# A change to a kernel

A Trainium2 kernel in raw Bass. Each change is traced through the code before it is run; then its result is given, and at the end why.

## The inputs

From the reference program:

~~~python
D_MODEL = 1024
BATCH = 1
SEQ = 256
DEPTH = 1
GRID_W = 64
CTX_LEN = 256
N_Q_HEADS = 8
N_KV_HEADS = 2
HEAD_DIM = 64
GROUP = N_Q_HEADS // N_KV_HEADS
ATTN_DIM = N_Q_HEADS * HEAD_DIM
KV_DIM = N_KV_HEADS * HEAD_DIM
CONV_DIM = D_MODEL - ATTN_DIM
MIX_DIM = ATTN_DIM + CONV_DIM
CONV_K = 3
OFF_K = ATTN_DIM
OFF_V = OFF_K + KV_DIM
OFF_B = OFF_V + KV_DIM
OFF_C = OFF_B + CONV_DIM
OFF_U = OFF_C + CONV_DIM
MIX_IN_DIM = OFF_U + CONV_DIM
D_FF = 2816
N_MOD = 9
ROPE_THETA = 10000.0
Q_BLOCK = 128
ATTN_SCALE = HEAD_DIM ** -0.5
EPS = 1e-6
A_GROUPS = 4
A_GROUP_DIM = 128
A_WIDTH = A_GROUPS * A_GROUP_DIM
CHUNK = 128
N_HEADS = 4
HEAD_DIM_2 = 128
B_WIDTH = N_HEADS * HEAD_DIM_2
KV_LATENT = 256
ROT_DIM = HEAD_DIM_2 // 4
IDX_HEADS = 4
IDX_DIM = 64
IDX_ROT = IDX_DIM // 4
TOPK_MAX = 256
ROPE_THETA_2 = 500000.0
N_BRANCHES = 2
PEER_HEADS = 8
PEER_KEY_DIM = 256
PEER_HALF = PEER_KEY_DIM // 2
N_KEYS = 128
N_EXPERTS = N_KEYS * N_KEYS
PEER_TOPK = 16
PEER_BLOCK = 128
def setup_inputs(seed=0):
    out = dict(first_inputs(seed))
    for name, value in second_inputs(seed + 1).items():
        if name != "x":
            out[name + "_2"] = value
    return out
def setup_inputs(seed=0):
    import zlib
    import numpy as np
    out = dict(_drawn_inputs(seed))
    spreads = {}
    factors = {'norm_ffn1': 3.909,
     'q_norm': 5.591,
     'k_norm': 5.942,
     'attn_out_norm': 3.184,
     'conv_out_norm': 3.26,
     'norm_ffn2': 3.898,
     'norm1_g_2': 2.845,
     'v_norm_g_2': 26.821,
     'v_norm_b_2': 25.757,
     'kv_norm_g_2': 8.0,
     'q_norm_g_2': 8.0,
     'k_norm_g_2': 8.0,
     'norm2_g_2': 37.784,
     'spatial_b_2': 3.754}
    for name, (base, spread) in spreads.items():
        noise = np.random.default_rng([zlib.crc32(name.encode()), seed]).standard_normal(out[name].shape)
        drawn = base * np.exp(spread * noise) if base else spread * noise
        out[name] = __import__('jax').numpy.asarray(drawn.astype(out[name].dtype))
    for name, factor in factors.items():
        out[name] = (out[name] * factor).astype(out[name].dtype)
    return out
~~~

## The kernel

This version passes the check below. Parts that the changes do not touch are left out, as marked.

~~~python
from contextlib import ExitStack
import numpy as np
import concourse.bass as bass
from concourse import mybir
F32 = mybir.dt.float32
U32 = mybir.dt.uint32
I32 = mybir.dt.int32
ALU = mybir.AluOpType
ACT = mybir.ActivationFunctionType
AX = mybir.AxisListType.X
EPS = 1e-6
BIG = 1e30
NS = 8
NSP = 4
AHEAD = 3
FR = mybir.dt.float32r
CV = {}
CVN = 0
for _n, _w in [("c2", 16), ("b_ada", 72), ("g_ffn1", 8), ("g_mix", 8), ("g_ffn2", 8), ("g_fin", 8),
               ("g_n1", 8), ("g_n2", 8), ("qn", 1), ("kn", 1), ("conv", 12), ("aon", 4), ("con", 4),
               ("kvn", 2), ("qn2", 1), ("kn2", 1)]:
    CV[_n] = (CVN, CVN + _w)
    CVN += _w
KC = {}
KCN = 0
for _n, _w in [("ident", 128), ("ones", 128), ("blk", 128), ("perm1", 128), ("perm2", 128), ("perm3", 128),
               ("cos1", 256), ("sin1", 256), ("cap", 512), ("iota", 16), ("inv2", 1), ("inv3", 1)]:
    KC[_n] = (KCN, KCN + _w)
    KCN += _w
class Queue:
    def __init__(self, sem):
        self.sem, self.count, self.items, self.seen = sem, 0, [], {}
    def wait(self, *tokens):
        for t in tokens:
            if t is None:
                continue
            if isinstance(t, list):
                self.wait(*t)
                continue
            sem, value = t
            if self.seen.get(sem.name, 0) >= value:
                continue
            self.seen[sem.name] = value
            self.items.append(lambda e, s=sem, v=value: e.wait_ge(s, v))
    def do(self, fn, *tokens):
        self.wait(*tokens)
        self.count += 1
        self.items.append(lambda e: fn(e).then_inc(self.sem, 1))
        return (self.sem, self.count)
    def quiet(self, fn, *tokens):
        self.wait(*tokens)
        self.items.append(fn)
    def dma(self, dst, src, sem, *tokens):
        self.wait(*tokens)
        self.items.append(lambda e: e.dma_start(dst, src).then_inc(sem, 16))
    def run(self, eng):
        for f in self.items:
            f(eng)
def program(nc, T, out, dbg=None):
    ctx = ExitStack()
    with ctx:
        def sb(name, shape, dt=F32):
            return ctx.enter_context(nc.sbuf_tensor(name, shape, dt))
        def sem(name):
            return ctx.enter_context(nc.semaphore(name))
        pe, dv, ac, po, sp = (Queue(sem("q_" + n)) for n in ("pe", "dve", "act", "pool", "sp"))
        psum = [ctx.enter_context(nc.psum_tensor(f"ps{i}", [128, 512], F32)) for i in range(8)]
        ring = sb("ring", [128, NS, 1024])
        with ExitStack() as once:
            WR, HR, AR = (once.enter_context(nc.sbuf_tensor(n, [128, w], FR))
                          for n, w in (("WR", 8192), ("HR", 8192), ("AR", 11264)))
        WF, HF, AA = (sb(n, [128, w]) for n, w in (("WF", 8192), ("HF", 8192), ("AF", 11264)))
        WS = WR[:, :].rearrange("p (s h c) -> p s h c", s=NSP, h=2)
        Hs = HR[:, :].rearrange("p (h k t) -> p h k t", h=2, k=8)
        XT = sb("XT", [128, 8, 512])
        AB = sb("AB", [128, 6144])
        F = sb("F", [128, 3, 512])
        cv = sb("cv", [128, CVN])
        kc = sb("kc", [128, KCN])
        sqf = sb("sq", [128, 1024])
        Rf = sb("R", [128, 1024])
        M = sb("M", [128, 72, 2])
# ... lines 83 to 88 left out
        def C(n):
            return cv[:, CV[n][0]:CV[n][1]]
        def K(n):
            return kc[:, KC[n][0]:KC[n][1]]
        free = {i: None for i in range(8)}
        turn = [0, [0, 1, 2, 3, 4, 5]]
        held = set()
        def bank():
            while True:
                b = turn[1][turn[0] % len(turn[1])]
                turn[0] += 1
                if b not in held:
                    return b
        s_w = [sem(f"w{i}") for i in range(NS)]
# ... lines 103 to 106 left out
        def fetch(src, n_cols, *first):
            n = len(raw_free)
            dst = ring[:, n % NS, 0:n_cols]
            sp.dma(dst, src, s_w[n % NS], raw_free[n - NS] if n >= NS else None, *first)
            raw_free.append(None)
            return dst, (s_w[n % NS], 16 * (n // NS + 1)), n
        def load(src, nk, nc_):
            dst, t, n = fetch(src, nk * nc_)
            return dst.rearrange("p (k c) -> p k c", k=nk), t, n
        def load_split(src, nk, nc_):
            cols = nk * nc_
            dst, (ws, wv), n = fetch(src, cols)
            m = len(hooks)
            hook = ([], [])
            hooks.append(hook)
            ac.items.append(lambda e: [f(e) for f in hook[0]])
            dv.items.append(lambda e: [f(e) for f in hook[1]])
            at = hooks[max(0, m - AHEAD)]
            hi, lo = WS[:, m % NSP, 0, 0:cols], WS[:, m % NSP, 1, 0:cols]
            gone = ws_free[m - NSP] if m >= NSP else None
            at[0].append(lambda e: e.wait_ge(ws, wv))
            if gone:
                at[0].append(lambda e: e.wait_ge(*gone))
            at[0].append(lambda e: e.copy(hi, dst).then_inc(s_hi, 1))
            at[1].append(lambda e: e.wait_ge(s_hi, m + 1))
            at[1].append(lambda e: e.tensor_tensor(lo, dst, hi.bitcast(F32), ALU.subtract).then_inc(s_lo, 1))
            raw_free[n] = (s_lo, m + 1)
            ws_free.append(None)
            return [v.rearrange("p (k c) -> p k c", k=nk) for v in (hi, lo)], (s_lo, m + 1), m
        def mm3(o, l, r, first, last, *tokens, mark=False):
            for i, (a, b_) in enumerate(((0, 0), (0, 1), (1, 0))):
                f = (lambda e, i=i, a=a, b_=b_: e.matmul(o, l[a], r[b_], start=(first and i == 0),
                                                        stop=(last and i == 2)))
                if (last or mark) and i == 2:
                    return pe.do(f, *tokens)
                pe.quiet(f, *tokens)
        def group(o, pairs, *tokens):
            n = len(pairs)
            for i, (l, r) in enumerate(pairs):
                f = (lambda e, l=l, r=r, i=i: e.matmul(o, l, r, start=(i == 0), stop=(i == n - 1)))
                if i == n - 1:
                    t = pe.do(f, *tokens)
                else:
                    pe.quiet(f, *tokens)
            return t
        def group3(o, ls, rs, *tokens):
            n = len(ls)
            for i in range(n):
                t = mm3(o, ls[i], rs[i], i == 0, i == n - 1, *tokens)
            return t
        def parts(dst, src, *tokens):
            t = dv.do(lambda e: e.tensor_copy(dst[0], src), *tokens)
            return dv.do(lambda e: e.tensor_tensor(dst[1], src, dst[0].bitcast(F32), ALU.subtract), t)
        def Hp(k, a, b_):
            return (Hs[:, 0, k, a:b_], Hs[:, 1, k, a:b_])
        s_c = sem("s_c")
        ncst = [0]
        def const(dst, src):
            sp.dma(dst, src, s_c)
            ncst[0] += 16
        s_x = [sem("s_x0"), sem("s_x1")]
        s_sb = sem("s_sb")
        const(cv[:, :], T["cvec"])
        const(K("ones"), T["kcst"][:, KC["ones"][0]:KC["ones"][1]])
        c_in = (s_c, 32)
        sbc = AB[:, 0:2048].rearrange("p (s k) -> p s k", s=2)
        junk = AB[:, 2048:3072]
        for i, n in enumerate(("c", "cctx")):
            sp.dma(sbc[:, i, :], T[n].partition_broadcast(128), s_sb)
        for k in range(0, 8, 4):
            sp.dma(XT[:, k:k + 4, :], T["xT"][:, k:k + 4, :], s_x[k // 4])
        x_in = [(s_x[0], 16), (s_x[1], 16)]
        s_c2 = sem("s_c2")
        s_c3 = sem("s_c3")
        k_in = (s_c3, 32)
        def const_rest():
            sp.dma(kc[:, 0:KC["ones"][0]], T["kcst"][:, 0:KC["ones"][0]], s_c3)
            sp.dma(kc[:, KC["ones"][1]:KCN], T["kcst"][:, KC["ones"][1]:KCN], s_c3)
            for i, n in enumerate(("vg", "vb", "bs")):
                sp.dma(bc[:, i, :], T[n].partition_broadcast(128), s_c2)
            sp.dma(wsp, T["wsp"], s_c2)
            sp.dma(posi, T["pos"].partition_broadcast(128), s_c2)
        bc = AB[:, 4096:5632].rearrange("p (i c) -> p i c", i=3)
        wsp = AB[:, 5632:6144]
        posi = AB[:, 3328:3584].bitcast(I32)
        c2_in = (s_c2, 80)
        t_sc = ac.do(lambda e: e.activation(sc2[:, :], C("c2"), ACT.Silu), c_in)
        t_sb = ac.do(lambda e: e.activation(AB[:, 0:2048], AB[:, 0:2048], ACT.Silu), (s_sb, 32))
        scv = sc2[:, :].rearrange("p (k s) -> p k s", k=8)
        m_tok = {}
        ada = [2 * 8]
        BA = C("b_ada")
        def ada_dve(idx, j):
            i = 8 * idx + j
            n = 2 if idx < 5 else 1
            dst, tw, s_ = fetch(T["w_adaT"][i], 1024)
            for q in range(n):
                o = dst if q == n - 1 else junk
                t = dv.do(lambda e, q=q, o=o: e.tensor_tensor_reduce(
                    o, dst, sbc[:, q, :], 1.0, 0.0, ALU.mult, ALU.add, Mr[:, i, q:q + 1]), tw, t_sb,
                    t_junk[0] if o is junk else None)
                if o is junk:
                    t_junk[0] = t
            raw_free[s_] = t
            return t
        def ada_tiles(n):
            for _ in range(n):
                i = ada[0]
                if i == 72:
                    return
                ada[0] += 1
                idx, j = divmod(i, 8)
                t = ada_dve(idx, j)
                if j == 7:
                    n_ = 2 if idx < 5 else 1
                    bb = BA[:, 8 * idx:8 * idx + 8].unsqueeze(2).broadcast_to([128, 8, n_])
                    m_tok[idx] = tok_ada[0] = dv.do(lambda e, idx=idx, n_=n_, bb=bb: e.tensor_tensor(
                        M[:, 8 * idx:8 * idx + 8, 0:n_], Mr[:, 8 * idx:8 * idx + 8, 0:n_], bb, ALU.add), t, c_in)
        tok_ada = [None]
        t_junk = [None]
        def ada_pe(j):
            b = 6 + j % 2
            for q, idx in enumerate((1, 0)):
                w, tw, s_ = load(T["w_ada"][8 * idx + j], 8, 128)
                raw_free[s_] = t = group(psum[b][:, 2 * q:2 * q + 2],
                                         [(w[:, k, :], scv[:, k, :]) for k in range(8)], tw, t_sc, free[b])
            for q, idx in enumerate((1, 0)):
                free[b] = dv.do(lambda e, q=q, idx=idx: e.tensor_scalar(
                    M[:, 8 * idx + j, :], psum[b][:, 2 * q:2 * q + 2], BA[:, 8 * idx + j:8 * idx + j + 1], None,
                    ALU.add), t, c_in)
            return free[b]
        def ada_pair(j):
            for idx in (1, 0):
                t = ada_dve(idx, j)
                t = dv.do(lambda e, idx=idx: e.tensor_scalar(
                    M[:, 8 * idx + j, :], Mr[:, 8 * idx + j, :], BA[:, 8 * idx + j:8 * idx + j + 1], None,
                    ALU.add), t, c_in)
            return t
        sqt = [None] * 4
        nsq = [0]
        nR = [0]
        kept = set()
        def half(n, N):
            w = N // 256
            while True:
                n[0] += n[0] % w
                q = n[0] % 4
                n[0] += w
                if n is nR or not kept.intersection(range(q, q + w)):
                    return q, w
        class Squares:
            def __init__(self, N, n, lhs="ones"):
                self.N, self.n, self.lhs, self.i = N, n, lhs, 0
            def add(self, src, tok_, scale=1.0, via=None, gone=None):
                N = self.N
                if self.i == 0:
                    self.q, self.w = half(nsq, N)
                    kept.update(range(self.q, self.q + self.w))
                    self.sum = sqf[:, 256 * self.q:256 * (self.q + self.w)]
                    self.ta = ac.do(lambda e: e.activation(self.sum, src, ACT.Square, scale=scale), tok_,
                                    sqt[self.q:self.q + self.w], c_in)
                else:
                    if via is None:
                        q, w = half(nsq, N)
                        via, gone = sqf[:, 256 * q:256 * (q + w)], sqt[q:q + w]
                    else:
                        q = None
                    ta = ac.do(lambda e: e.activation(via, src, ACT.Square, scale=scale), tok_, gone, c_in)
                    self.ta = po.do(lambda e: e.tensor_tensor(self.sum, self.sum, via, ALU.add), ta, self.ta)
                    if q is not None:
                        sqt[q:q + w] = [self.ta] * w
                self.i += 1
                return self.ta
            def flush(self):
                self.b = b = bank()
                self.t = pe.do(lambda e: e.matmul(psum[b][:, 0:self.N], K(self.lhs), self.sum, start=True,
                                                  stop=True), self.ta, free[b], c_in, self.lhs != "ones" and k_in or None)
                sqt[self.q:self.q + self.w] = [self.t] * self.w
                kept.difference_update(range(self.q, self.q + self.w))
            def root(self, inv, mul=None):
                assert self.i == self.n
                self.flush()
                q, w = half(nR, self.N)
                r = Rf[:, 256 * q:256 * (q + w)]
                src = psum[self.b][:, 0:self.N]
                if mul is None:
                    t1 = dv.do(lambda e: e.tensor_scalar(r, src, inv, EPS, ALU.mult, ALU.add), self.t)
                    free[self.b] = t1
                else:
                    t1 = dv.do(lambda e: e.scalar_tensor_tensor(out=r, in0=src, scalar=inv, in1=mul[0],
                                                                op0=ALU.mult, op1=ALU.mult), self.t, mul[1])
                    free[self.b] = t1
                    t1 = dv.do(lambda e: e.tensor_scalar(r, r, EPS, None, ALU.add), t1)
                t2 = dv.do(lambda e: e.reciprocal(r, r), t1)
                t3 = ac.do(lambda e: e.activation(r, r, ACT.Sqrt), t2)
                return r, t3
        def rms(srcs, N, inv, toks, lhs="ones"):
            a = Squares(N, len(srcs), lhs)
            for s, t in zip(srcs, toks):
                a.add(s, t)
            return a.root(inv)
        ft = [None, None, None]
        nf = [0]
        def modulated(gain, ishift, N, toks, ht_free, root=None):
            for i in (ishift, ishift + 1):
                while i not in m_tok:
                    ada_tiles(1)
            ns = N // 256
            sh, scl = M[:, 8 * ishift:8 * ishift + 8, :], M[:, 8 * ishift + 8:8 * ishift + 16, :]
            tc = dv.do(lambda e: e.scalar_tensor_tensor(
                out=co[:, :, 0:ns], in0=scl[:, :, 0:ns], scalar=1.0,
                in1=C(gain).unsqueeze(2).broadcast_to([128, 8, ns]), op0=ALU.add, op1=ALU.mult),
                m_tok[ishift + 1], m_tok[ishift], c_in)
            r, tr = root() if root else rms([XT[:, k, 0:N] for k in range(8)], N, 1.0 / 1024, toks)
            done, late = [], None
            def rest(k, f, td):
                done.append(parts(Hp(k, 0, N), F[:, f, 0:N], td, ht_free))
                ft[f] = done[-1]
            for k in range(8):
                f = nf[0] % 3
                nf[0] += 1
                for s in range(N // 256):
                    a = slice(256 * s, 256 * s + 256)
                    td = dv.do(lambda e, k=k, s=s, a=a, f=f: e.scalar_tensor_tensor(
                        out=F[:, f, a], in0=XT[:, k, a], scalar=co[:, k, s:s + 1], in1=r[:, a],
                        op0=ALU.mult, op1=ALU.mult), tc, tr, toks[k], ft[f])
                    td = ac.do(lambda e, k=k, s=s, a=a, f=f: e.activation(
                        F[:, f, a], F[:, f, a], ACT.Identity, bias=sh[:, k, s:s + 1]), td)
                if late:
                    rest(*late)
                late = (k, f, td)
            rest(*late)
            return done
        def scaled(gain, srcs, N, toks, rr, dst, *ws):
            r, tr = rr
            return [dv.do(lambda e, k=k: e.scalar_tensor_tensor(
                out=dst(k), in0=srcs[k], scalar=C(gain)[:, k:k + 1], in1=r, op0=ALU.mult, op1=ALU.mult),
                tr, toks[k], *ws) for k in range(len(srcs))]
        def plain(gain, srcs, N, toks, inv, dst, *ws, lhs="ones"):
            return scaled(gain, srcs, N, toks, rms(srcs, N, inv, toks, lhs), dst, *ws)
        def scaled_parts(gain, srcs, N, toks, rr, dst, *ws):
            r, tr = rr
            done = []
            for k in range(len(srcs)):
                f = nf[0] % 3
                nf[0] += 1
                td = dv.do(lambda e, k=k, f=f: e.scalar_tensor_tensor(
                    out=F[:, f, 0:N], in0=srcs[k], scalar=C(gain)[:, k:k + 1], in1=r, op0=ALU.mult,
                    op1=ALU.mult), tr, toks[k], ft[f])
                done.append(parts(dst(k), F[:, f, 0:N], td, *ws))
                ft[f] = done[-1]
            return done
        def project(wsrc, rhs, N, toks, *ws):
            b = bank()
            nk = len(rhs)
            at = 0
            while at < nk:
                n = min(8, nk - at)
                (wh, wl), tw, m = load_split(wsrc[:, at * 128:(at + n) * 128], n, 128)
                for k in range(n):
                    i = at + k
                    t = mm3(psum[b][:, 0:N], (wh[:, k, :], wl[:, k, :]), rhs[i], i == 0, i == nk - 1,
                            tw, free[b], toks[i], *ws, mark=(k == n - 1))
                ws_free[m] = t
                at += n
            return b, t
        sgt = [None, None]
        def ffn(win, wout, N, gain, im, toks, act_free, ht_free, more=(0, 0), root=None, after=None):
            h = root if isinstance(root, list) else modulated(gain, im, N, toks, ht_free, root)
            rounds = [range(0, 22)] if N == 256 else [range(0, 11), range(11, 22)]
            nj = len(rounds[0])
            Ar = AR[:, :].rearrange("p (h k t) -> p h k t", h=2, k=nj)
            tm, new = None, [None] * 8
            for rn, js in enumerate(rounds):
                at = []
                for i, j in enumerate(js):
                    b1, t1 = project(T[win][j], [Hp(k, 0, N) for k in range(8)], N, h)
                    b2, t2 = project(T[win][22 + j], [Hp(k, 0, N) for k in range(8)], N, h)
                    q = j % 2
                    ta = ac.do(lambda e, q=q, b1=b1: e.activation(sg[:, q, 0:N], psum[b1][:, 0:N], ACT.Silu),
                               t1, sgt[q])
                    free[b1] = ta
                    td = dv.do(lambda e, q=q, b2=b2: e.tensor_tensor(
                        sg[:, q, 0:N], sg[:, q, 0:N], psum[b2][:, 0:N], ALU.mult), ta, t2)
                    free[b2] = td
                    sgt[q] = td = parts((Ar[:, 0, i, :], Ar[:, 1, i, :]), sg[:, q, 0:N], td, act_free)
                    at.append(td)
                    ada_tiles(more[0])
                while im + 2 not in m_tok:
                    ada_tiles(1)
                if tm is None:
                    ns = N // 256
                    tm = dv.do(lambda e: e.tensor_scalar(
                        m2h[:, :, 0:ns], M[:, 8 * im + 16:8 * im + 24, 0:ns], 0.5, None, ALU.mult), m_tok[im + 2])
                for d in range(8):
                    b, t = project(T[wout][d][:, 128 * js[0]:128 * js[0] + 128 * nj],
                                   [(Ar[:, 0, k, :], Ar[:, 1, k, :]) for k in range(nj)], N, at)
                    for s in range(N // 256):
                        a = slice(256 * s, 256 * s + 256)
                        td = dv.do(lambda e, d=d, s=s, a=a, b=b: e.scalar_tensor_tensor(
                            out=XT[:, d, a], in0=psum[b][:, a], scalar=m2h[:, d, s:s + 1], in1=XT[:, d, a],
                            op0=ALU.mult, op1=ALU.add), t, tm, new[d])
                    free[b] = td
                    new[d] = td
                    ada_tiles(more[1])
                    if after and rn == len(rounds) - 1:
                        after(d, td)
                act_free = t
            return new, t
        def copy_out(eng, dst, b, src, *tokens):
            if eng is ac:
                t = ac.do(lambda e: e.copy(dst, src), *tokens)
            else:
                t = dv.do(lambda e: e.tensor_copy(dst, src), *tokens)
            free[b] = t
            return t
        dumps = []
        def dump(name, ap, *toks):
            if dbg is not None and name in dbg:
                dumps.append((dbg[name], ap))
                s = sem("dbg_" + name)
                po.dma(dbg[name], ap, s, *toks)
                for q_ in (dv, ac):
                    q_.wait((s, 16))
        acc = []
        a = Squares(512, 8)
        for k in range(8):
            f = k % 3
            ta = a.add(XT[:, k, :], x_in[k // 4], via=F[:, f, :], gone=ft[f])
            ft[f] = ta if k else None
        h1 = [None] * 8
        pend_ = []
        def first_h(j, tm):
            t = dv.do(lambda e: e.scalar_tensor_tensor(
                out=co[:, j, :], in0=M[:, 8 + j, :], scalar=1.0, in1=C("g_ffn1")[:, j:j + 1].broadcast_to([128, 2]),
                op0=ALU.add, op1=ALU.mult), tm)
            f = nf[0] % 3
            nf[0] += 1
            for s in range(2):
                c_ = slice(256 * s, 256 * s + 256)
                td = dv.do(lambda e, s=s, c_=c_: e.scalar_tensor_tensor(
                    out=F[:, f, c_], in0=XT[:, j, c_], scalar=co[:, j, s:s + 1], in1=r1_[:, c_],
                    op0=ALU.mult, op1=ALU.mult), t, tr1, ft[f])
                td = ac.do(lambda e, s=s, c_=c_: e.activation(
                    F[:, f, c_], F[:, f, c_], ACT.Identity, bias=M[:, j, s:s + 1]), td)
            if pend_:
                rest_(*pend_.pop())
            pend_.append((j, f, td))
        def rest_(j, f, td):
            h1[j] = ft[f] = parts(Hp(j, 0, 512), F[:, f, :], td)
        td5 = ada_pair(5)
        td6 = ada_pair(6)
        r1_, tr1 = a.root(1.0 / 1024)
        tp = [ada_pe(0)]
        td7 = ada_pair(7)
        for j, tm in ((0, tp[0]), (5, td5), (6, td6)):
            first_h(j, tm)
        for j in range(1, 5):
            tp.append(ada_pe(j))
            first_h(j, tp[j])
            if j == 2:
                first_h(7, td7)
        rest_(*pend_.pop())
        const_rest()
        def follow(N, n_acc=1):
            def f(d, td):
                if d == 0:
                    acc[:] = [Squares(N, 8) for _ in range(n_acc)]
                acc[0].add(XT[:, d, 0:N], td)
                if n_acc == 2:
                    acc[1].add(XT[:, d, 0:N], td, scale=C("g_fin")[:, d:d + 1])
            return f
        x, t_pe = ffn("f1i", "f1o", 512, "g_ffn1", 0, [x_in] * 8, None, None, more=(2, 1), root=h1,
                      after=follow(512))
        assert ada[0] == 72
        dump("x1", XT[:, :, :], x)
        h = modulated("g_mix", 3, 512, x, t_pe, root=lambda: acc[0].root(1.0 / 1024))
        todo = []
        def fill(n=1):
            for _ in range(n):
                if todo:
                    todo.pop(0)()
        def together(*gens, each=1):
            gens = list(gens)
            while gens:
                for g in list(gens):
                    try:
                        next(g)
                    except StopIteration:
                        gens.remove(g)
                fill(each)
# ... lines 498 to 508 left out
        PT = AB[:, 0:2048].rearrange("p (j k q) -> p j k q", j=2, k=2 * 2)
        def MX(k):
            return Hp(k, 256, 512)
        aa_free = t_pe
        tok = {}
        H256 = [Hp(k, 0, 256) for k in range(8)]
        H512 = [Hp(k, 0, 512) for k in range(8)]
        def natural(src, dst, ntok, h):
            (wh, wl), tw, m = load_split(src, 8, 128)
            b = bank()
            for i in range(ntok):
                t = group3(psum[b][:, 128 * i:128 * i + 128],
                           [Hp(k, 128 * i, 128 * i + 128) for k in range(8)],
                           [(wh[:, k, :], wl[:, k, :]) for k in range(8)], tw, free[b], h)
            ws_free[m] = t
            return b, t
# ... lines 525 to 534 left out
        def conv_tile(j, which):
            def f():
                b, t = project(T["mi"][7 + j + 4 * which], H256, 256, h)
                tok["ht"] = t
                if which == 0:
                    tok["gb", j] = copy_out(ac, gb[:, j, :], b, psum[b][:, 0:256], t, aa_free)
                elif which == 1:
                    tok["gc", j] = copy_out(ac, gc[:, j, :], b, psum[b][:, 0:256], t, aa_free)
                else:
                    free[b] = tok["p", j] = dv.do(lambda e: e.tensor_tensor(
                        pz[:, j, 1:257], gc[:, j, :], psum[b][:, 0:256], ALU.mult), t, tok["gc", j], tz)
            return f
        for j in range(4):
            for which in (1, 2, 0):
                todo.append(conv_tile(j, which))
        def rope(dst, src, tin, perm, cos, sin, ti, *ws):
            b = bank()
            tmp = tmp_at[0]
            tp = pe.do(lambda e: e.matmul(psum[b][:, 0:256], K(perm), src, start=True, stop=True), tin, free[b], k_in)
            t1 = dv.do(lambda e: e.tensor_tensor(tmp[:, ti, :], psum[b][:, 0:256], sin, ALU.mult), tp, *ws)
            free[b] = t1
            t2 = dv.do(lambda e: e.tensor_tensor(dst, src, cos, ALU.mult), tp, t1)
            return dv.do(lambda e: e.tensor_tensor(dst, dst, tmp[:, ti, :], ALU.add), t2)
        def head_norm(key, X, gain, N, inv, lhs, rot, ti):
            a = Squares(N, 1, lhs)
            a.add(X, tok[key])
            yield
            rr = a.root(inv)
            yield
            (t,) = scaled(gain, [X], N, [tok[key]], rr, lambda k: X)
            yield
            X_ = X[:, 0:256]
            tok[key] = rope(X_, X_, t, *rot, ti)
# ... lines 568 to 570 left out
        together(head_norm(("q", 1), qT[:, 1, :], "qn", 256, 1.0 / 64, "blk", rot1, 0),
                 head_norm(("k", 1), kT[:, 1, :], "kn", 512, 1.0 / 64, "blk", rot1, 1))
        def softmax_rows(Sap, Pap, n, scale, *toks):
            c = 4 * (n % 8)
            m, nm, su, ri = (small[:, c + i:c + i + 1] for i in range(4))
            t1 = dv.do(lambda e: e.reduce_max(m, Sap, AX), *toks)
            t2 = dv.do(lambda e: e.tensor_scalar(nm, m, -scale, None, ALU.mult), t1)
            t3 = ac.do(lambda e: e.activation(Pap, Sap, ACT.Exp, bias=nm, scale=scale, accum_out=su), t2, *toks)
            t4 = dv.do(lambda e: e.reciprocal(ri, su), t3)
            t5 = dv.do(lambda e: e.tensor_scalar(Pap, Pap, ri, None, ALU.mult), t4)
            return t5, t3
# ... lines 582 to 584 left out
        def attention(heads, score, nk, P_, PT_, values, finish):
            items = [(hd, i) for hd in heads for i in range(2)]
            state = {}
            def front(n):
                hd, i = items[n]
                q = n_sm[0] % 4
                state[n] = (q, score(hd, i, P_[:, q, :], n_sm[0], p_use[q]))
                n_sm[0] += 1
            def back(n):
                hd, i = items[n]
                q, tp = state[n]
                b = bank()
                for k in range(nk):
                    t = pe.do(lambda e, k=k: e.transpose(
                        psum[b][:, 128 * k:128 * k + 128], P_[:, q, 128 * k:128 * k + 128], K("ident")),
                        tp, free[b])
                p_use[q] = t
                state["c", hd, i] = copy_out(
                    ac, PT_[:, hd % 2, :, 128 * i:128 * i + 128], b,
                    psum[b][:, 0:128 * nk].rearrange("p (k q) -> p k q", k=nk), t, pt_use[hd % 2])
            def pv(hd):
                pt_use[hd % 2] = values(hd, [state["c", hd, 0], state["c", hd, 1]])
                finish(hd, pt_use[hd % 2])
            N_ = len(items)
            for n in range(N_ + 3):
                if n < N_:
                    front(n)
                if 2 <= n < N_ + 2:
                    back(n - 2)
                if n >= 4 and n % 2 == 0:
                    pv(items[n - 4][0])
                if n == N_ + 2 and N_ % 2 == 0:
                    pass
                yield
        def score1(hd, i, P_, n, pu):
            o, j, kv = 64 * (hd % 2), hd // 2, hd // 4
            b = bank()
            t = pe.do(lambda e: e.matmul(
                psum[b][:, :], qT[o:o + 64, j, 128 * i:128 * i + 128], kT[o:o + 64, kv, :],
                start=True, stop=True), tok["q", j], tok["k", kv], free[b])
            tp, rd = softmax_rows(psum[b][:, :], P_, n, 0.125, t, pu, aa_free)
            free[b] = rd
            return tp
        bo = [None]
        def values1(hd, ts):
            o, kv = 64 * (hd % 2), hd // 4
            if hd % 2 == 0:
                bo[0] = bank()
                held.add(bo[0])
            b = bo[0]
            return group(psum[b][o:o + 64, 0:256],
                         [(vN[:, k, 64 * kv:64 * kv + 64], PT[:, hd % 2, k, :]) for k in range(4)],
                         ts, tok["v"], free[b])
        def finish1(hd, t):
            if hd % 2:
                b = bo[0]
                held.discard(b)
                tok["a", hd // 2] = copy_out(ac, aT[:, hd // 2, :], b, psum[b][:, 0:256], t)
# ... lines 643 to 646 left out
        def conv(j):
            t = dv.do(lambda e: e.tensor_scalar(cs[:, j, :], pz[:, j, 0:256], cvw[:, 3 * j:3 * j + 1], None,
                                                ALU.mult), tok["p", j])
            yield
            for i in (1, 2):
                t = dv.do(lambda e, i=i: e.scalar_tensor_tensor(
                    out=cs[:, j, :], in0=pz[:, j, i:i + 256], scalar=cvw[:, 3 * j + i:3 * j + i + 1],
                    in1=cs[:, j, :], op0=ALU.mult, op1=ALU.add), t)
            yield
            tok["c", j] = dv.do(lambda e: e.tensor_tensor(cs[:, j, :], cs[:, j, :], gb[:, j, :], ALU.mult),
                                t, tok["gb", j])
        fill(3)
        def convs():
            for j in range(4):
                while ("gb", j) not in tok:
                    fill(1)
                yield from conv(j)
# ... lines 664 to 667 left out
        for j in range(4):
            a2.add(cs[:, j, :], tok["c", j])
        r2 = a2.root(1.0 / 512)
        for j in range(4):
            a1.add(aT[:, j, :], tok["a", j])
        cb = scaled_parts("con", [cs[:, j, :] for j in range(4)], 256, [tok["c", j] for j in range(4)], r2,
                          lambda k: MX(4 + k), hx_free)
        r1 = a1.root(1.0 / 512)
        ca = scaled_parts("aon", [aT[:, j, :] for j in range(4)], 256, [tok["a", j] for j in range(4)], r1,
                          lambda k: MX(k), hx_free)
        nx = []
        fol = follow(256)
        for d in range(8):
            b, t = project(T["mo"][d], [MX(4 + k) for k in range(4)] + [MX(k) for k in range(4)], 256, cb + ca)
            free[b] = td = dv.do(lambda e, d=d, b=b: e.scalar_tensor_tensor(
                out=XT[:, d, 0:256], in0=psum[b][:, 0:256], scalar=M[:, 40 + d, 0:1], in1=XT[:, d, 0:256],
                op0=ALU.mult, op1=ALU.add), t, m_tok[5])
            nx.append(td)
            fol(d, td)
        dump("x2", XT[:, :, :], nx)
        x, t_pe = ffn("f2i", "f2o", 256, "g_ffn2", 6, nx, t, tok["ht"],
                      root=lambda: acc[0].root(1.0 / 1024), after=follow(256, 2))
        ra = acc[0].root(1.0 / 1024)
        rsq = F[:, 0, 0:256]
        t = dv.do(lambda e: e.tensor_tensor(rsq, ra[0], ra[0], ALU.mult), ra[1], ft[0])
        rb = acc[1].root(1.0 / 1024, (rsq, t))
        ft[0] = t
        xs = [XT[:, k, 0:256] for k in range(8)]
        x = scaled("g_fin", xs, 256, x, ra, lambda k: XT[:, k, 0:256])
        nf[0] = 0
        ft[0] = x[7]
        dump("x3", XT[:, :, :], x)
        h = scaled_parts("g_n1", xs, 256, x, rb, lambda k: Hp(k, 0, 256), t_pe)
        uT = AA[:, 0:1024].rearrange("p (j t) -> p j t", j=4)
        vA = AA[:, 1024:2048].rearrange("p (c d) -> p c d", c=2)
# ... lines 703 to 720 left out
        posf = AB[:, 3840:4096]
        gt = sgx = XT[:, :, 256:512]
        ya_p = [(Hs[:, 0, k, 256:512], Hs[:, 1, k, 256:512]) for k in range(4)]
        yb_p = [(Hs[:, 0, 4 + k, 256:512], Hs[:, 1, 4 + k, 256:512]) for k in range(4)]
        aa_free = t_pe
        st = small[:, 32:48]
        TWO_PI = 2 * np.pi
        C1 = 6.28125
        C2 = float(np.round((TWO_PI - C1) * 2 ** 22) / 2 ** 22)
        C3 = float(np.float32(TWO_PI - C1 - C2))
        MAGIC = 12582912.0
        PI_ = 3.1415925
        def tables():
            t0 = dv.do(lambda e: e.tensor_copy(posf, posi), c2_in)
            for i, inv in enumerate(("inv3", "inv2")):
                o = 2 - 2 * i
                sn, cn, nn = rt[:, o, :], rt[:, o + 1, :], rt[:, 4, :]
                t1 = dv.do(lambda e, inv=inv: e.tensor_scalar(ang, posf, K(inv), None, ALU.mult), t0, c_in)
                t1 = dv.do(lambda e, nn=nn: e.tensor_scalar(nn, ang, 1.0 / TWO_PI, MAGIC, ALU.mult, ALU.add), t1)
                t1 = dv.do(lambda e, nn=nn: e.tensor_scalar(nn, nn, MAGIC, None, ALU.subtract), t1)
# ... lines 741 to 752 left out
        def proj2(key, n, dst, func=None):
            def f():
                b, t = project(T["w2"][n], H256, 256, h)
                tok["ht"] = t
                if func is None:
                    tok[key] = copy_out(ac, dst, b, psum[b][:, 0:256], t, aa_free)
                else:
                    tok[key] = free[b] = ac.do(lambda e: e.activation(dst, psum[b][:, 0:256], func), t, aa_free,
                                               nx[7])
            return f
        def vtile(j):
            def f():
                b, t = natural(T["w2"][9 + j], None, 2, h)
                tok["ht"] = t
                tok["vA", j] = free[b] = ac.do(lambda e: e.activation(
                    vA[:, :, 128 * j:128 * j + 128], psum[b][:, 0:256].rearrange("p (c d) -> p c d", c=2),
                    ACT.Gelu_apprx_tanh), t, aa_free)
            return f
# ... lines 771 to 785 left out
        def rope2(key, X, perm, o, ti):
            yield
            tok[key] = rope(X, X, tok[key], perm, rt[:, o + 1, :], rt[:, o, :], ti, tok["rt", o], aa_free)
# ... lines 789 to 859 left out
        def head_norm2(key, X, gain, ti):
            while key not in tok:
                fill(1)
            a = Squares(256, 1)
            a.add(X, tok[key])
            yield
            rr = a.root(1.0 / 128)
            yield
            (t,) = scaled(gain, [X], 256, [tok[key]], rr, lambda k: X)
            yield
            tok[key] = rope(X, X, t, "perm2", rt[:, 1, :], rt[:, 0, :], ti, tok["rt", 0])
# ... lines 871 to 876 left out
        def score2(hd, i, P_, n, pu):
            b = bank()
            t = pe.do(lambda e: e.matmul(psum[b][:, 0:256], q2[:, hd, 128 * i:128 * i + 128], k2,
                                         start=True, stop=True), tok["q2", hd], tok["k2"], free[b])
            t = free[b] = dv.do(lambda e: e.scalar_tensor_tensor(
                out=P_, in0=psum[b][:, 0:256], scalar=S2, in1=sel[:, i, :], op0=ALU.mult, op1=ALU.min),
                t, tok["sel", i], pu, aa_free)
            return softmax_rows(P_, P_, n, 1.0, t)[0]
        def values2(hd, ts):
            bo[0] = b = bank()
            return group(psum[b][:, 0:256], [(v2[:, k, :], PT2[:, hd % 2, k, :]) for k in range(2)],
                         ts, tok["v2"], free[b])
        def finish2(hd, t):
            b = bo[0]
            tok["yb", hd] = free[b] = parts(yb_p[hd], psum[b][:, 0:256], t, nx)
# ... lines 892 to 931 left out
        tm = []
# ... lines 933 to 962 left out
        r, tr = acc[0].root(1.0 / 1024)
# ... lines 964 to 973 left out
        turn[0] = 0
        def turned(dst, srcs, toks, t_, half):
            def f():
                b = bank()
                for k in range(4):
                    kk = 4 * half + k
                    t = pe.do(lambda e, k=k, kk=kk: e.transpose(
                        psum[b][:, 128 * k:128 * k + 128], srcs[kk][:, 128 * t_:128 * t_ + 128], K("ident")),
                        toks[kk], free[b])
                tok["n", dst is hN, t_, half] = copy_out(
                    ac, dst[:, t_, 512 * half:512 * half + 512], b, psum[b][:, :], t, wo_done)
            return f
# ... lines 986 to 990 left out
        D = F[:, :, :].rearrange("p a b -> p (a b)")[:, 0:1024].rearrange("p (s c) -> p s c", s=8)
        at = [8192]
        def take(*shape, dt=F32):
            n = int(np.prod(shape))
            a = AA[:, at[0]:at[0] + n]
            at[0] += n
            assert at[0] <= 11264
            if dt is not F32:
                a = a.bitcast(dt)
            return a.rearrange("p (a b) -> p a b", a=shape[0]) if len(shape) == 2 else a
# ... lines 1001 to 1016 left out
        def queries(hd):
            for j in (2 * hd, 2 * hd + 1):
                b, t = project(T["wq"][j], H256, 256, h)
                tok["qp", j] = copy_out(ac, qp[:, j, :], b, psum[b][:, 0:256], t, ties, c2_in, tya[0])
            tok["wq"] = t
# ... lines 1022 to 1076 left out
        def run(g):
            for _ in g:
                pass
# ... lines 1080 to 1094 left out
        def more_work():
            while work:
                try:
                    next(work[0])
                    return
                except StopIteration:
                    work.pop(0)
# ... lines 1102 to 1105 left out
        NE = len(gbuf)
        gbuf += [(ring[:, i, :], "wq") for i in range(NS)]
        gbuf += [(r_[:, 1024 * i:1024 * i + 1024], "wq") for r_, n in ((WF, 8), (HF, 4)) for i in range(n)]
        NB = len(gbuf)
# ... lines 1110 to 1112 left out
        def gather(tab, t_, k):
            n = order.pop(0)
            buf, start = gbuf[n]
            cnt, before = g_use.get(n, (0, None))
            po.wait(tok["wq_all"] if start == "wq" else start, before, tok["idx", t_, k // 16])
            po.items.append(lambda e: e.indirect_dma_start(
                buf, None, T[tab], bass.IndirectOffsetOnAxis(ap=idx[:, t_, k:k + 1], axis=0)
            ).then_inc(s_g[n], 16))
            g_use[n] = (cnt + 1, "due")
            return buf, (s_g[n], 16 * (cnt + 1)), n
        def let_go(n, t):
            g_use[n] = (g_use[n][0], t)
            order.append(n)
# ... lines 1126 to 1151 left out
        def finish(t_, t):
            ab = 6 - 2 * t_
            for half_ in range(2):
                a = slice(512 * half_, 512 * half_ + 512)
                t1 = dv.do(lambda e, a=a, half_=half_: e.tensor_tensor(
                    yN[:, t_, a], yN[:, t_, a], psum[ab + half_][:, :], ALU.add), t, tok["n", False, t_, half_])
                sp.dma(out[128 * t_:128 * t_ + 128, a], yN[:, t_, a], s_out, t1)
# ... lines 1159 to 1184 left out
        dump("gate", gate, tg[1, 7])
        sp.wait((s_out, 64))
        block = ctx.enter_context(nc.Block())
        @block.tensor
        def _(e):
            pe.run(e)
        @block.vector
        def _(e):
            dv.run(e)
        @block.scalar
        def _(e):
            ac.run(e)
        @block.gpsimd
        def _(e):
            po.run(e)
        @block.sync
        def _(e):
            sp.run(e)
# ... lines 1203 to 1205 left out
    def put(n, a):
        k[:, KC[n][0]:KC[n][1]] = a
# ... lines 1208 to 1239 left out
        half = rot // 2
# ... lines 1241 to 1247 left out
def tiles(w, nc=128):
    kk, n = w.shape
    return np.ascontiguousarray(
        w.reshape(kk // 128, 128, n // nc, nc).transpose(2, 1, 0, 3).reshape(n // nc, 128, -1))
def layout(i):
    def cols(v):
        v = np.asarray(v)
        return v.reshape(-1, 128).T
# ... lines 1256 to 1262 left out
    vec = {
# ... lines 1264 to 1266 left out
        "qn": np.tile(i["q_norm"][0], 2)[:, None], "kn": np.tile(i["k_norm"][0], 2)[:, None],
# ... lines 1268 to 1289 left out
DBG = {}
def kernel(**inputs):
# ... lines 1292 to 1295 left out
    arrays, T = {}, {}
    for name, a in lay.items():
        a = np.ascontiguousarray(a)
        arrays[f"in_{name}"] = a
        T[name] = nc.dram_tensor(f"in_{name}", a.shape, mybir.dt.from_np(a.dtype), kind="ExternalInput").ap()
    out = nc.dram_tensor("out_0", (256, 1024), F32, kind="ExternalOutput").ap()
    dbg = {n: nc.dram_tensor("dbg_" + n, s, d, kind="ExternalOutput").ap() for n, (s, d) in DBG.items()}
# ... lines 1303 to 1306 left out
~~~

## The check

Each version is built for the chip and then run in the instruction-level simulator with its race detector on. The run must end, and the outputs must be finite and agree with the reference within bounds. A version can fail by a data race, a semaphore race, a deadlock, NaN or inf, wrong values, a read of memory that it has not written, or a refusal by the build. The simulator fills memory that was never written with NaN and refuses most reads of bytes that still belong to an earlier tile. The race detector takes semaphore waits and drains, with what follows from them, as order. Queue order serves between TensorE's matmuls and transposes, except in the row-tile case below; on another engine it does not order a compute instruction's write after an earlier compute instruction's read, whatever the distance. It also counts as data races, when nothing orders them, two engines on one PSUM bank and 32-partition quadrant, reads included; two matmuls from different row tiles of one tiling mode into one bank and quadrant; and two Pool instructions in which different Q7 cores both read or both write the same 16 partitions, the cores being counted from each operand's start partition. A wait on an engine's compute instruction covers its earlier compute instructions. Most reads of SBUF or PSUM bytes last written under another tensor's name are refused, padding included.

## Change 1, to the kernel above

~~~diff
--- before.py
+++ after.py
@@ -173,8 +173,6 @@
         junk = AB[:, 2048:3072]
         for i, n in enumerate(("c", "cctx")):
             sp.dma(sbc[:, i, :], T[n].partition_broadcast(128), s_sb)
-        for k in range(0, 8, 4):
-            sp.dma(XT[:, k:k + 4, :], T["xT"][:, k:k + 4, :], s_x[k // 4])
         x_in = [(s_x[0], 16), (s_x[1], 16)]
         s_c2 = sem("s_c2")
         s_c3 = sem("s_c3")
@@ -225,11 +223,14 @@
         tok_ada = [None]
         t_junk = [None]
         def ada_pe(j):
-            b = 6 + j % 2
+            b = 3 + j
             for q, idx in enumerate((1, 0)):
                 w, tw, s_ = load(T["w_ada"][8 * idx + j], 8, 128)
                 raw_free[s_] = t = group(psum[b][:, 2 * q:2 * q + 2],
                                          [(w[:, k, :], scv[:, k, :]) for k in range(8)], tw, t_sc, free[b])
+            return t
+        def ada_add(j, t):
+            b = 3 + j
             for q, idx in enumerate((1, 0)):
                 free[b] = dv.do(lambda e, q=q, idx=idx: e.tensor_scalar(
                     M[:, 8 * idx + j, :], psum[b][:, 2 * q:2 * q + 2], BA[:, 8 * idx + j:8 * idx + j + 1], None,
@@ -265,6 +266,15 @@
                     self.sum = sqf[:, 256 * self.q:256 * (self.q + self.w)]
                     self.ta = ac.do(lambda e: e.activation(self.sum, src, ACT.Square, scale=scale), tok_,
                                     sqt[self.q:self.q + self.w], c_in)
+                elif self.i == self.n - 1:
+                    q, w = half(nsq, N)
+                    via = sqf[:, 256 * q:256 * (q + w)]
+                    sc = 1.0 if scale is None else scale
+                    ta = dv.do(lambda e: e.scalar_tensor_tensor(out=via, in0=src, scalar=sc, in1=src, op0=ALU.mult,
+                                                                op1=ALU.mult), tok_, sqt[q:q + w], c_in)
+                    if sc != 1.0 if isinstance(sc, float) else True:
+                        ta = dv.do(lambda e: e.tensor_scalar(via, via, sc, None, ALU.mult), ta)
+                    self.last = (q, w, via, ta)
                 else:
                     if via is None:
                         q, w = half(nsq, N)
@@ -279,9 +289,16 @@
                 return self.ta
             def flush(self):
                 self.b = b = bank()
-                self.t = pe.do(lambda e: e.matmul(psum[b][:, 0:self.N], K(self.lhs), self.sum, start=True,
-                                                  stop=True), self.ta, free[b], c_in, self.lhs != "ones" and k_in or None)
+                kw = None if self.lhs == "ones" else k_in
+                one = self.n == 1
+                f = lambda e: e.matmul(psum[b][:, 0:self.N], K(self.lhs), self.sum, start=True, stop=one)
+                self.t = pe.do(f, self.ta, free[b], c_in, kw)
                 sqt[self.q:self.q + self.w] = [self.t] * self.w
+                if not one:
+                    q, w, via, ta = self.last
+                    self.t = pe.do(lambda e: e.matmul(psum[b][:, 0:self.N], K(self.lhs), via, start=False,
+                                                      stop=True), ta)
+                    sqt[q:q + w] = [self.t] * w
                 kept.difference_update(range(self.q, self.q + self.w))
             def root(self, inv, mul=None):
                 assert self.i == self.n
@@ -307,6 +324,16 @@
             return a.root(inv)
         ft = [None, None, None]
         nf = [0]
+        def shifted(k, f, ns, td, sh, *ws):
+            for s in range(ns):
+                c_ = slice(256 * s, 256 * s + 256)
+                hi, lo = Hp(k, 256 * s, 256 * s + 256)
+                th = ac.do(lambda e, s=s, c_=c_, hi=hi: e.activation(
+                    hi, F[:, f, c_], ACT.Identity, bias=sh[:, s:s + 1]), td[s], *ws)
+                t = dv.do(lambda e, s=s, c_=c_, hi=hi, lo=lo: e.scalar_tensor_tensor(
+                    out=lo, in0=F[:, f, c_], scalar=sh[:, s:s + 1], in1=hi.bitcast(F32), op0=ALU.add,
+                    op1=ALU.subtract), th)
+            return t
         def modulated(gain, ishift, N, toks, ht_free, root=None):
             for i in (ishift, ishift + 1):
                 while i not in m_tok:
@@ -320,18 +347,17 @@
             r, tr = root() if root else rms([XT[:, k, 0:N] for k in range(8)], N, 1.0 / 1024, toks)
             done, late = [], None
             def rest(k, f, td):
-                done.append(parts(Hp(k, 0, N), F[:, f, 0:N], td, ht_free))
+                done.append(shifted(k, f, ns, td, sh[:, k, :], ht_free))
                 ft[f] = done[-1]
             for k in range(8):
                 f = nf[0] % 3
                 nf[0] += 1
-                for s in range(N // 256):
+                td = []
+                for s in range(ns):
                     a = slice(256 * s, 256 * s + 256)
-                    td = dv.do(lambda e, k=k, s=s, a=a, f=f: e.scalar_tensor_tensor(
+                    td.append(dv.do(lambda e, k=k, s=s, a=a, f=f: e.scalar_tensor_tensor(
                         out=F[:, f, a], in0=XT[:, k, a], scalar=co[:, k, s:s + 1], in1=r[:, a],
-                        op0=ALU.mult, op1=ALU.mult), tc, tr, toks[k], ft[f])
-                    td = ac.do(lambda e, k=k, s=s, a=a, f=f: e.activation(
-                        F[:, f, a], F[:, f, a], ACT.Identity, bias=sh[:, k, s:s + 1]), td)
+                        op0=ALU.mult, op1=ALU.mult), tc, tr, toks[k], ft[f]))
                 if late:
                     rest(*late)
                 late = (k, f, td)
@@ -381,6 +407,7 @@
                 at = []
                 for i, j in enumerate(js):
                     b1, t1 = project(T[win][j], [Hp(k, 0, N) for k in range(8)], N, h)
+                    ada_tiles(more[0])
                     b2, t2 = project(T[win][22 + j], [Hp(k, 0, N) for k in range(8)], N, h)
                     q = j % 2
                     ta = ac.do(lambda e, q=q, b1=b1: e.activation(sg[:, q, 0:N], psum[b1][:, 0:N], ACT.Silu),
@@ -391,7 +418,6 @@
                     free[b2] = td
                     sgt[q] = td = parts((Ar[:, 0, i, :], Ar[:, 1, i, :]), sg[:, q, 0:N], td, act_free)
                     at.append(td)
-                    ada_tiles(more[0])
                 while im + 2 not in m_tok:
                     ada_tiles(1)
                 if tm is None:
@@ -429,6 +455,11 @@
                 for q_ in (dv, ac):
                     q_.wait((s, 16))
         acc = []
+        tp = [ada_pe(0)]
+        for k in range(0, 8, 4):
+            sp.dma(XT[:, k:k + 4, :], T["xT"][:, k:k + 4, :], s_x[k // 4])
+        td5 = ada_pair(5)
+        tp.append(ada_pe(1))
         a = Squares(512, 8)
         for k in range(8):
             f = k % 3
@@ -442,31 +473,30 @@
                 op0=ALU.add, op1=ALU.mult), tm)
             f = nf[0] % 3
             nf[0] += 1
+            td = []
             for s in range(2):
                 c_ = slice(256 * s, 256 * s + 256)
-                td = dv.do(lambda e, s=s, c_=c_: e.scalar_tensor_tensor(
+                td.append(dv.do(lambda e, s=s, c_=c_: e.scalar_tensor_tensor(
                     out=F[:, f, c_], in0=XT[:, j, c_], scalar=co[:, j, s:s + 1], in1=r1_[:, c_],
-                    op0=ALU.mult, op1=ALU.mult), t, tr1, ft[f])
-                td = ac.do(lambda e, s=s, c_=c_: e.activation(
-                    F[:, f, c_], F[:, f, c_], ACT.Identity, bias=M[:, j, s:s + 1]), td)
+                    op0=ALU.mult, op1=ALU.mult), t, tr1, ft[f]))
             if pend_:
-                rest_(*pend_.pop())
+                last_h(*pend_.pop())
             pend_.append((j, f, td))
-        def rest_(j, f, td):
-            h1[j] = ft[f] = parts(Hp(j, 0, 512), F[:, f, :], td)
-        td5 = ada_pair(5)
+        def last_h(j, f, td):
+            h1[j] = ft[f] = shifted(j, f, 2, td, M[:, j, :])
         td6 = ada_pair(6)
         r1_, tr1 = a.root(1.0 / 1024)
-        tp = [ada_pe(0)]
+        tp.append(ada_pe(2))
+        first_h(5, td5)
+        first_h(6, td6)
+        first_h(0, ada_add(0, tp[0]))
         td7 = ada_pair(7)
-        for j, tm in ((0, tp[0]), (5, td5), (6, td6)):
-            first_h(j, tm)
-        for j in range(1, 5):
-            tp.append(ada_pe(j))
-            first_h(j, tp[j])
-            if j == 2:
-                first_h(7, td7)
-        rest_(*pend_.pop())
+        tp += [ada_pe(j) for j in range(3, 5)]
+        first_h(1, ada_add(1, tp[1]))
+        first_h(7, td7)
+        for j in range(2, 5):
+            first_h(j, ada_add(j, tp[j]))
+        last_h(*pend_.pop())
         const_rest()
         def follow(N, n_acc=1):
             def f(d, td):
@@ -476,9 +506,9 @@
                 if n_acc == 2:
                     acc[1].add(XT[:, d, 0:N], td, scale=C("g_fin")[:, d:d + 1])
             return f
-        x, t_pe = ffn("f1i", "f1o", 512, "g_ffn1", 0, [x_in] * 8, None, None, more=(2, 1), root=h1,
+        x, t_pe = ffn("f1i", "f1o", 512, "g_ffn1", 0, [x_in] * 8, None, None, more=(1, 2), root=h1,
                       after=follow(512))
-        assert ada[0] == 72
+        ada_tiles(72)
         dump("x1", XT[:, :, :], x)
         h = modulated("g_mix", 3, 512, x, t_pe, root=lambda: acc[0].root(1.0 / 1024))
         todo = []
~~~

### Trace

1. Hunks in order.
 - The `XT` loads leave the head of the SP queue.
 - `ada_pe` moves to bank `3 + j`, and its DVE half becomes `ada_add`.
 - `Squares.add` squares the last source on DVE into a `sqf` slot. `flush` adds a second matmul with `start=False`.
 - `shifted` is new: ACT writes `hi` into H, DVE writes `lo`. `modulated` uses it.
 - `ffn` moves `ada_tiles(more[0])` between its two projections.
 - The opening is reordered: `ada_pe(0)`, `XT`, `ada_pair(5)`, `ada_pe(1)`, squares, and so on. `first_h` and `last_h` use `shifted`.
 - The first `ffn` gets `more=(1, 2)` in place of `(2, 1)`, and the assert becomes `ada_tiles(72)`.

2. Banks. `ada_pe(0..4)` uses banks 3 to 7, all with `free` None. The one `bank()` call in this stretch is in `a.root`, which takes bank 0. The first ffn projections then take 1, 2, 3, and so on, and `free[3]` to `free[5]` hold the `ada_add` tokens by then. `ada_add` waits for the second group of its bank, which PE finishes after the first. No bank is shared unordered.

3. Opening ring traffic. `ada_pe(0)` takes fetches 0, 1; pair 5 takes 2, 3; `ada_pe(1)` takes 4, 5; pair 6 takes 6, 7; `ada_pe(2)` takes 8, 9; pair 7 takes 10, 11; `ada_pe(3)` and `ada_pe(4)` take 12 to 15. Fetch 8 waits for PE's group of fetch 0, fetch 10 for pair 5 on DVE, fetch 14 for pair 6. Each consumer sits earlier in its queue than anything needing the new fetch. `XT` on SP has no wait in front that depends on it. No cycle here.

4. Squares. With N=512 the sum holds slots 0, 1 and the last square takes 2, 3, waiting `sqt[2:4]`. With two accumulators at N=256, two slots are kept and the last squares take the two others alternately, so they differ. Is the scaled version right? `src*sc*src` times `sc` again gives the square of `sc*src`, and the conditional parses as "not a float, or not 1.0". The second matmul waits for its `ta`, and PE runs the pair in order into one bank with the first clearing the bits. With n=1, `one` closes the group. The printed multi-source inputs (`XT`, `cs`, `aT`) are in SBUF, so the Trainium skill's limit of one PSUM tensor input per VectorE instruction is not touched there.

5. `shifted`. ACT's `hi` waits `td[s]` and `ht_free`. DVE's `lo` waits `th`, so it inherits both. `ft[f]` becomes the last `lo`, behind both ACT reads of `F`. `M` is covered since `td` follows `tc` or `tm` on DVE. FR outputs from ACT already occur in `e.copy(hi, dst)`. The value `lo = F + sh - hi` is the same split as before.

6. Count of ada tiles, `ada[0]` starting at 16. Round one: 11 columns at one each reaches 27, and idx 2 (tiles 16 to 23) is in `m_tok`, so the `while` adds none. Eight `d` at two each reaches 43. Round two: 54, then 70. `ada_tiles(72)` then issues tiles 70 and 71, two fetches, directly after `ffn`. Before the change, the sequence ended inside the `d` loop with no such tail.

7. Can the ring stall? `fetch` makes SP wait `raw_free[n - NS]` with NS=8. `load_split` number m puts its ACT copy and DVE subtract at `hooks[max(0, m - AHEAD)]`, three splits earlier. So DVE at hook m-3 blocks until DMA m has landed, and nothing that DMA needs may stand behind that hook in DVE's queue or wait for work that does.
 Column loop, fetches L A L per j: hook of the first L (fetch n) holds the split of fetch n+5, needing `raw_free[n-3]`, an older split. Hook of the second holds fetch n+6, needing `raw_free[n-2]`, the ada of j-1, already ahead in DVE. Closed.
 Output loop: nk=11 gives two loads, so L L A A per d at n to n+3. Hook of the first holds fetch n+5, needing at most n-3. Hook of the second holds fetch n+8, needing `raw_free[n]`, split three hooks before. Closed in the steady state, with no slack past fetch n+9.

8. Transitions. From j=10 to d=0: the second hook holds the split of fetch n+7, needing n-1, an older split. From d=7 of round one into round two, d=6 being L L A A at p: the second hook of d=6 holds the next L after d=7, at p+8, needing `raw_free[p]`. Both close.

9. The end of round two. Let d=6 take fetches p, p+1 (splits u, u+1) and adas p+2, p+3. d=7 takes p+4, p+5 (splits u+2, u+3) and adas p+6, p+7. `ada_tiles(72)` takes p+8, p+9. The next fetch is p+10, and the next split is u+4.
 Split u+4 is placed at hook u+1, the second load of d=6. Its DVE item is `e.wait_ge(s_hi, m + 1)`; the ACT copy before it waits `e.wait_ge(ws, wv)`, the DMA of fetch p+10 or a later one.
 SP issues fetch p+10 only after `raw_free[p+2]`. That is the DVE token of d=6's first ada tile, set by `raw_free[s_] = t` in `ada_dve`.
 Where is that ada in DVE's queue? `project` runs first and appends hook u+1; the residual update follows, and `ada_tiles(more[1])` comes after it. So the ada lies behind hook u+1.

10. Does anything break the loop? Some lines before the first attention loads are left out. `modulated("g_mix", ...)` fetches nothing, since m_tok 3 and 4 exist. If a plain fetch came first, the split's fetch would be still later, and SP is in order, so it would still stand behind p+10. A later split certainly exists: `conv_tile` calls `project`. SP's `seen` holds only older DVE tokens (from d=5's adas), so the wait is really emitted. The cycle is DVE hook u+1 → ACT copy → DMA p+10 → SP wait on the DVE ada → DVE behind hook u+1. It depends on no timing.

11. Weighing. The bank move, the split squares and `shifted` close on their waits. The tail `ada_tiles(72)` pushes the next split load two ring slots further while its hook stays put, and the ring of eight cannot span it. The forecast is a deadlock near the end of the first ffn, on every schedule, before any output is written.

Verdict before the run: it deadlocks (chance of passing: 4 in 100).

### Result

The version deadlocked.

~~~text
DeadlockException: Deadlock detected!
simulate(): machine quiescent with 17 timeline(s) still parked — deadlock:
  core 0 I-11573: parked on SemWait { wait: SyncWait { sync_type: semaphore, id: 109, ant_name: Some("w4"), wait_mode: sem_ge_imm, wait_value: Some(304), wait_reg: None }, receive_overhead_ns: 4 }
  core 0 I-13261: parked on SemWait { wait: SyncWait { sync_type: semaphore, id: 102, ant_name: Some("q_act"), wait_mode: sem_ge_imm, wait_value: Some(55), wait_reg: None }, receive_overhead_ns: 8 }
  core 0 I-15703: parked on SemWait { wait: SyncWait { sync_type: semaphore, id: 101, ant_name: Some("q_dve"), wait_mode: sem_ge_imm, wait_value: Some(249), wait_reg: None }, receive_overhead_ns: 0 }
  core 0 I-1870: parked on SemWait { wait: SyncWait { sync_type: semaphore, id: 103, ant_name: Some("q_pool"), wait_mode: sem_ge_imm, wait_value: Some(12), wait_reg: None }, receive_overhead_ns: 12 }
  core 0 I-8225: parked on SemWait { wait: SyncWait { sync_type: semaphore, id: 113, ant_name: Some("s_hi"), wait_mode: sem_ge_imm, wait_value: Some(77), wait_reg: None }, receive_overhead_ns: 7 }
[cut]
~~~

## Trying a fix

Step 9 found it: `s_hi` 77 is split 76 at hook 73, `w4` 304 is its fetch 148, and `q_dve` 249 is the ada of fetch 140, behind that hook. The tail `ada_tiles(72)` takes fetches 146 and 147; those two tiles must come before the splits.

~~~diff
--- before.py
+++ after.py
@@ -507,7 +507,8 @@
                     acc[1].add(XT[:, d, 0:N], td, scale=C("g_fin")[:, d:d + 1])
             return f
+        ada_tiles(2)
         x, t_pe = ffn("f1i", "f1o", 512, "g_ffn1", 0, [x_in] * 8, None, None, more=(1, 2), root=h1,
                       after=follow(512))
-        ada_tiles(72)
+        assert ada[0] == 72
         dump("x1", XT[:, :, :], x)
         h = modulated("g_mix", 3, 512, x, t_pe, root=lambda: acc[0].root(1.0 / 1024))
~~~

Two tiles now precede hook 0, so 16 + 2 + 11 + 16 + 11 + 16 gives 72 and no tail remains. Split 76 stays at hook 73, but its fetch waits for split 72 instead of an ada. Hook 0 now reaches fetch 23, which needs only fetch 15, consumed by `ada_pe(4)` on PE. The remaining risk is a later fault that the deadlock hid, such as a left-out user of `Squares` with a PSUM source or an interleaved last slot. Chance of passing: 84 in 100.

The patched version passed the check.

The run confirms the forecast; the version was not run on a chip. The patch cures the cycle. It gives up the draining call and takes two tiles, 16 and 17, ahead of the first `ffn`, so that tiles 70 and 71 fall in its last `d`. "must come before the splits" is too strong: by the same count some earlier slots inside `ffn` would also do. "needs only fetch 15" covers its own wait; SP issues fetches 16 to 22 first. The feared hidden fault did not show.

## Why change 1 failed

The rule comes from the code: queues run in order, the ring has eight slots, and a split's wait stands three splits early, so whatever frees its slot, or the slot of a fetch that SP issues before it, must neither stand behind that hook nor wait for work that does. Before the change the tiles ran out at d=3 of the second round, so only splits freed the next slots. A chip would hang too; the Trainium skill's page on hangs lists unsatisfiable semaphore waits (not run).

The trace in hindsight. The forecast was right. Step 9 decided it, with u=72 and p=138, and the counts in step 6 that it rests on hold. The "three hooks before" in step 7 counts from that split's own hook; from the second load's hook it is four, which changes nothing. Steps 9 and 10 left open whether an omitted plain fetch comes before the next split; the `w4` value 304 settles that none does. The trace named no second fault, and the patched version showed none.

To carry over. When a change moves or adds plain ring fetches between split loads whose wait is hoisted `AHEAD` splits, recount, inside each loop and where it is entered and left, whether the hoisted load's slot, or that of a fetch issued before it, is freed by work that stands behind that hook or waits for work that does.
